# A change to a kernel

A Trainium2 kernel in raw Bass. Each change is traced through the code before it is run; then its result is given, and at the end why.

## The inputs

From the reference program:

~~~python
D_MODEL = 2048
BATCH = 1
SEQ = 256
DEPTH = 1
DEC_BATCH = 8
DEC_SEQ = 8
PAST_LEN = 2048
PAGE_SIZE = 128
MIX = D_MODEL
HEAD_DIM = 64
ATT_WIDTH = MIX // 2
N_HEADS = ATT_WIDTH // HEAD_DIM
SSM_WIDTH = MIX // 4
SSM_GROUP = 16
N_SSM_GROUPS = SSM_WIDTH // SSM_GROUP
SSM_STATE = 64
CONV_CH = MIX // 4
CONV_K = 3
ATT_PATTERNS = ((128, 1), (512, 4), (2048, 16))
ATT_SPAN = 128
ATT_BLOCK = 128
ATT_MAX_WINDOW = 2048
D_FF = -(-8 * D_MODEL // (3 * 256)) * 256
IN_COLS = 3 * ATT_WIDTH + SSM_WIDTH + 3 * CONV_CH
SPLITS = (ATT_WIDTH, 2 * ATT_WIDTH, 3 * ATT_WIDTH, 3 * ATT_WIDTH + SSM_WIDTH,
          3 * ATT_WIDTH + SSM_WIDTH + CONV_CH, 3 * ATT_WIDTH + SSM_WIDTH + 2 * CONV_CH)
DT_MIN = 0.001
DT_MAX = 0.1
RMS_EPS = 1e-6
NEG = -1e30
kernel_name = 'hymba_s5_shortconv_dilated_swa_step'
~~~

The reference program's inputs, by name, type and shape:

~~~text
x_prompt: float32 [1, 256, 2048]
x_sample: float32 [8, 8, 2048]
cache_kv: float32 [1, 8, 2048, 2, 16, 64]
state_conv: float32 [1, 8, 2, 512]
state_ssm_re: float32 [1, 8, 32, 64]
state_ssm_im: float32 [1, 8, 32, 64]
g_mix_norm: float32 [1, 2048]
w_in: float32 [1, 2048, 5120]
ssm_a_re: float32 [1, 32, 64]
ssm_a_im: float32 [1, 32, 64]
ssm_log_dt: float32 [1, 32]
ssm_b_re: float32 [1, 32, 64, 16]
ssm_b_im: float32 [1, 32, 64, 16]
ssm_c_re: float32 [1, 32, 16, 64]
ssm_c_im: float32 [1, 32, 16, 64]
ssm_d: float32 [1, 32, 16]
ssm_w_glu: float32 [1, 512, 512]
ssm_b_glu: float32 [1, 512]
conv_w: float32 [1, 3, 512]
g_out: float32 [1, 2048]
w_out: float32 [1, 2048, 2048]
g_ffn_norm: float32 [1, 2048]
w_gate: float32 [1, 2048, 5632]
w_up: float32 [1, 2048, 5632]
w_down: float32 [1, 5632, 2048]
g_final: float32 [2048]
~~~

## The kernel

This version passes the check below. Parts that the changes do not touch are left out, as marked.

~~~python
import math
from contextlib import ExitStack
import concourse.bass as bass
import numpy as np
from concourse import mybir
ALU = mybir.AluOpType
ACT = mybir.ActivationFunctionType
AX = mybir.AxisListType
F32 = mybir.dt.float32
F32R = mybir.dt.float32r
I32 = mybir.dt.int32
ds = bass.ds
P = 128
D_MODEL, SEQ, DEC_BATCH, DEC_SEQ, PAST_LEN = 2048, 256, 8, 8, 2048
NT = SEQ + DEC_BATCH * DEC_SEQ
# ... lines 16 to 28 left out
SCALE = HEAD_DIM ** -0.5
PATTERNS = ((128, 1), (512, 4), (2048, 16))
ZH, ZGB, ZGC, ZU, ZQ, ZK, ZV = 0, 4, 8, 12, 16, 24, 32
NF = 8
# ... lines 33 to 37 left out
KEYS = KEYS_OLD + 512
KEY_TILES = KEYS // P
KQ = KEYS // 4
KW = KQ + 32
KU = 2 * P
KN = KEYS // KU
KS = 4
K_PARTS = ((0, 3), (3, KN))
NP = len(K_PARTS)
# ... lines 47 to 49 left out
UNIT = 1024
# ... lines 51 to 60 left out
LATE_SLOTS = (57, 61)
LATE = len(LATE_SLOTS)
SCAN0, SCAN1, SCAN2, SCAN_END = 24, 36, 43, 65
PAIRED = 6
# ... lines 65 to 68 left out
TURN, VALUES, OUTPUT = 6, 7, 12
# ... lines 70 to 88 left out
        at = 8 * (DEC_BATCH - 1) - 32 * j
# ... lines 90 to 103 left out
V_MIX, V_OUT, V_FFN, V_FIN, V_D, V_GLU, V_CW = 0, 16, 32, 48, 64, 68, 72
V_ARE, V_AIM, V_DT = 84, 100, 116
V_END = 132
# ... lines 107 to 114 left out
        self.eng, self.sem, self.done, self.it, self.per = eng, sem, 0, None, 0
    def value(self):
        return self.done if self.it is None else self.it * self.per + self.done
    def __call__(self, ins, wait=True):
# ... lines 119 to 123 left out
        self.it, self.per, self.start = it, per, self.done
# ... lines 125 to 127 left out
        self.it = None
def build(nc, a, o):
    with ExitStack() as ctx:
        base = (nc.sbuf_base + 63) // 64 * 64
        def at(name, shape, dt=F32, offset=None):
# ... lines 133 to 136 left out
            def take(self, name, shape, dt=F32):
                t = at(name, shape, dt, self.pos)
                self.pos += (4 * int(np.prod(shape[1:])) + 31) // 32 * 32
                assert self.pos <= self.end, (name, self.pos, self.end)
                return t
        TILE = NT * 4
# ... lines 143 to 145 left out
        END = H0 + 112640
        ZEND = H0 + ZT * TILE
        assert base + END <= nc.sbuf_usable_end
        keep = Region(0, X0)
        ident = keep.take("ident", [P, P])
        ones = keep.take("ones", [P, P])
        vec = keep.take("vec", [P, V_END])
# ... lines 153 to 159 left out
        rsum = keep.take("rsum", [P, DEC_BATCH])
# ... lines 161 to 168 left out
        xs = scan_place.take("xs", [P, 2, NT])
# ... lines 170 to 191 left out
        xs_odd = at("xs_odd", [P, 2, NT], F32, H0 + ZH * TILE)
        osb_late = at("osb_late", [P, LATE, 2 * P], F32, H0 + ZH * TILE)
# ... lines 194 to 198 left out
        ptk_late = [at("ptk_late0", [P, 4, 32], F32, H0 + ZH * TILE + 16 * P), powers_place.take("ptk_late1", [P, 4, 32])]
        ah = at("ah", [P, 2 * NC, NT], F32R, H0 + ZK * TILE)
        al = at("al", [P, 2 * NC, NT], F32R, H0 + ZV * TILE)
        upper = Region(ZEND, END)
        kv = upper.take("kv", [P, KV_ROOM])
        hb_more = upper.take("hb_more", [P, 2, NT])
        sall = upper.take("sall", [P, 4, KW])
        ptk = upper.take("ptk", [P, 4, KW])
        qst = upper.take("qst", [P, 2, NF, 32])
        mask = upper.take("mask", [P, KQ])
        mask_new = upper.take("mask_new", [P, NEW_W])
# ... lines 210 to 217 stand in the diff
        ho = upper.take("ho", [P, 2, ST, STEP1])
        wglu = at("wglu", [P, NC, SSM_WIDTH], F32, static)
        cu = at("cu", [P, NC, CL], F32, static)
# ... lines 221 to 225 left out
        params = Region(early.end, early.end + 16 * KW)
# ... lines 227 to 237 left out
        ps = ctx.enter_context(nc.psum_tensor("ps", [P, 8, 512], F32))
        names = """vec_in ident_in halo_in b_in mask_in pmask_in c_in h0_in glu_in
        state_stored k_stored v_stored conv_stored stored
        ones_set sq_ready sq_added sq_used pool_sq var_ready root_ready rstd_step rstd_ready m_hi m_lo
# ... lines 242 to 249 stand in the diff
        a_hi a_lo a_gain u_turned hb_pair
        conv_taps cu_ready conv_kept conv_done m_ready pool_step dve_step
# ... lines 252 to 254 left out
        S = {n: ctx.enter_context(nc.semaphore(n)) for n in names}
# ... lines 256 to 259 left out
        GEMMS = {"gu": (a["w_gu"], N_IN + N_OUT, D_FF // 512, U_IN, 2),
# ... lines 261 to 289 left out
        def scan_parts(s):
            return [(i, part) for i in range(ST) for part in range(5) if scan_slot(i, part) == s]
# ... lines 292 to 298 stand in the diff
            r, odd = divmod(s - PROMPT0, 2)
            return [r] if 0 <= r < NF and odd == step else []
        GLU0 = PROMPT0 + 5
        def turn_order(r):
            return (0, 1)
        def fills(s):
# ... lines 305 to 313 stand in the diff
                middle.append((5, ("glu", s - GLU0)))
            if s == SUM_SSM:
                middle.append((5, ("sum", 1)))
            if s == SUM_CONV:
                middle.append((5, ("sum", 2)))
            for b in batches(s, OUTPUT):
                if b >= LATE:
# ... lines 321 to 327 stand in the diff
                end.append((5, ("po", r)))
            for r in prompt_pair(s, 1):
                end += [(6, ("ppt", r, 0)), (7, ("ppt", r, 1)), (5, ("vs", r))]
# ... lines 331 to 342 stand in the diff
            here = [("k", b, NP * i + part) for i in range(KS) for b in batches(s, i) for part in range(NP)]
            here += [("v", b, j) for b in range(DEC_BATCH) for j in range(KEY_TILES) if value_slot(b, j) == s]
# ... lines 345 to 392 left out
        def _(sy):
            def unit(u):
                if raw_last(u) is not None:
                    sy.wait_ge(S["w_lo"], RAW + raw_last(u) + 1)
                if u >= RAW_TO and raw_place(u) == RAW - 1:
                    sy.wait_ge(S["v_used"], KEY_TILES * DEC_BATCH)
                sy.dma_start(raw[:, raw_place(u), :], weight(u)).then_inc(RAW_IN[raw_place(u)], 16)
            def load_kv(n):
# ... lines 401 to 403 left out
                for kind in ("k", "v"):
                    before = [m for m in range(KV_DONE[n] + 1) if KV_ORDER[m][0] == kind]
                    if before:
                        _, b, i = KV_ORDER[before[-1]]
                        if kind == "k":
                            sy.wait_ge(S["k_used"], KS * b + i // NP + 1)
                        else:
                            sy.wait_ge(S["v_used"], KEY_TILES * b + i + 1)
# ... lines 412 to 414 left out
                if kind == "k":
                    c0, c1 = K_PARTS[i % NP]
                    src = a["ck"][KN * b + c0:KN * b + c1, :, 512 * (i // NP):512 * (i // NP) + 512].rearrange("c p n -> p c n")
                    sy.dma_start(kv_place(n).rearrange("p (c n) -> p c n", n=512), src).then_inc(KV_IN[n % KV], 16)
                else:
                    sy.dma_start(kv_place(n), a["cv"][KEY_TILES * b + i, :, :]).then_inc(KV_IN[n % KV], 16)
            def load_x(c):
                sy.dma_start(x1[:, 4 * c:4 * c + 4, :], a["xt"][:, 4 * c:4 * c + 4, :]).then_inc(S[f"x_back{c}"], 16)
            def at_slot(s):
                if s == 4:
                    sy.dma_start(ident[:], a["consts"][:, 0:P]).then_inc(S["ident_in"], 16)
                    sy.dma_start(halo[:, :, 2:], a["halo"]).then_inc(S["halo_in"], 16)
                    sy.dma_start(bmat[:], a["ssm_b"]).then_inc(S["b_in"], 16)
                if s == 8:
                    sy.dma_start(cmat[:], a["ssm_c"]).then_inc(S["c_in"], 16)
                    sy.dma_start(h0[:], a["state"]).then_inc(S["h0_in"], 16)
                    sy.dma_start(mask[:], a["consts"][:, C_PAST:C_NEW]).then_inc(S["mask_in"], 16)
                    sy.dma_start(mask_new[:], a["consts"][:, C_NEW:C_PROMPT]).then_inc(S["mask_in"], 16)
                if s == 15:
                    sy.wait_ge(S["z_done"], 4)
                    for h in range(2):
                        sy.dma_start(zr[64 * h:64 * h + 64], z[64 - 64 * h:128 - 64 * h, ZU:ZU + NC, :]).then_inc(S["u_turned"], 16)
                if s == PROMPT0 + 4:
                    sy.wait_ge(S["z_done"], 20)
                    sy.dma_start(o["kv"][:, 0:NF, :], z[:, ZK:ZV, :]).then_inc(S["k_stored"], 16)
                if s == PROMPT0 + 8:
                    sy.wait_ge(S["z_done"], 28)
                    sy.dma_start(o["kv"][:, NF:2 * NF, :], z[:, ZV:ZT, :]).then_inc(S["v_stored"], 16)
# ... lines 443 to 466 left out
            sy.dma_start(vec[:], a["vecs"]).then_inc(S["vec_in"], 16)
            sy.dma_start(x1[:, 0, :], a["xt"][:, 0, :]).then_inc(S["x_tile"], 16)
            half = slice(UNIT // 2, UNIT)
            sy.dma_start(raw[:, 0, half], weight(0)[:, half]).then_inc(RAW_IN[0], 16)
            sy.dma_start(x1[:, 1, :], a["xt"][:, 1, :]).then_inc(S["x_in0"], 16)
            for j in range(1, U_IN):
                sy.dma_start(x1[:, 2 * j:2 * j + 2, :], a["xt"][:, 2 * j:2 * j + 2, :]).then_inc(S[f"x_in{j}"], 16)
                if j == 1:
                    for kk in range(2):
                        half = slice(512 * kk, 512 * kk + 512)
                        sy.dma_start(raw[:, 1, half], weight(1)[:, half]).then_inc((S["half_next"], RAW_IN[1])[kk], 16)
# ... lines 478 to 487 left out
            def weights(which):
                src, first, pairs, units, _ = GEMMS[which]
# ... lines 490 to 507 left out
        def _(act):
# ... lines 509 to 515 left out
            def gained_high(first, c, n=4):
                for i in range(n * c, n * c + n):
                    act.activation(xh[:, i, :], x1[:, i, :], ACT.Copy, scale=vec[:, first + i:first + i + 1]).then_inc(S["m_hi"], 1)
# ... lines 519 to 521 left out
            def high(u):
                act.wait_ge(RAW_IN[raw_place(u)], 16 * raw_count(u))
                act.wait_ge(S["unit_done"], u + 1)
                act.activation(whi[:, u % SPL, :], raw[:, raw_place(u), :], ACT.Copy).then_inc(S["w_hi"], 1)
# ... lines 526 to 532 left out
            def decays(i):
                if i:
                    act.wait_ge(S["x_scan"], i)
                act.activation(dec[:], keep_m[:], ACT.Copy, scale=decay[:, i:i + 1]).then_inc(S["dec_ready"], 1)
            def mixed_high(first, tile):
                for c in range(NC):
                    act.wait_ge(S["m_ready"], (0 if first == ZU else NC) + c + 1)
                    act.activation(xh[:, tile + c, :], z[:, first + c, :], ACT.Copy).then_inc(S["m_hi"], 1)
            def queries(b):
                if b >= 2:
                    act.wait_ge(S["k_used"], KS * (b - 1))
                if b == 0:
                    act.wait_ge(S["q_zero"], 1)
                    act.wait_ge(S["z_done"], 12)
                for e in range(2):
                    h = slice(64 * e, 64 * e + 64)
                    for i in range(2):
                        act.activation(qst[h, b % 2, i:NF:2, 16 * i + 8 * e:16 * i + 8 * e + 8],
                                       z[h, ZQ + i:ZQ + NF:2, SEQ + 8 * b:SEQ + 8 * b + 8], ACT.Copy).then_inc(S["q_ready"], 1)
            def spread_maxima(b):
                act.wait_ge(S["s_max"], b + 1)
                for j in range(4):
                    act.activation(quads[0:32, j, :], smax[32 * j:32 * j + 32, 0:4], ACT.Copy).then_inc(S["s_spread"], 1)
            def spread_bias(b):
# ... lines 557 to 570 stand in the diff
            def move_output(b):
                act.wait_ge(S["o_turned"], TURNS.index(b) + 1)
                bank = 7 if b < LATE else 4
                for e in range(2):
                    for i in range(2):
                        src = ps[64 * e:64 * e + 64, bank, P * i:P * i + P].rearrange("p (c n) -> p c n", n=32)
                        act.activation(z[64 * e:64 * e + 64, ZQ + i:ZQ + NF:2, SEQ + 8 * b:SEQ + 8 * b + 8],
                                       src[:, :, 16 * i + 8 * e:16 * i + 8 * e + 8], ACT.Copy).then_inc(S["o_moved"], 1)
            def prompt_exponents(r):
                act.wait_ge(S["ps_max"], r + 1)
                for e in range(2):
                    for t, (lo, hi) in enumerate(((0, P), (P, 3 * P))):
                        n = 2 * e + t
                        act.activation(sp[:, e, lo:hi], sp[:, e, lo:hi], ACT.Exp, bias=pmax[:, 1, n:n + 1],
                                       scale=SCALE, accum_out=pmax[:, 2, n:n + 1]).then_inc(S["pp_exp"], 1)
            def prompt_probabilities(r):
                for n, e in enumerate(turn_order(r)):
# ... lines 588 to 590 left out
                    act.activation(ptp[:, e], ps[:, 6 + e, 0:3 * P], ACT.Copy).then_inc(S["ppt_moved"], 1)
            def att_high(i):
# ... lines 593 to 597 left out
                act.activation(ah[:, i, 0:SEQ], z[:, ZQ + i, 0:SEQ], ACT.Copy, scale=vec[:, gain:gain + 1]).then_inc(S["a_hi"], 1)
            half = slice(0, UNIT // 2)
            act.dma_start(raw[:, 0, half], weight(0)[:, half]).then_inc(S["half_in"], 16)
            act.wait_ge(S["vec_in"], 16)
            act.activation(rtmp[:, 0:1], vec[:, 0:1], ACT.Copy)
            for u in range(2):
# ... lines 604 to 606 left out
                for kk in range(2):
                    half = slice(512 * kk, 512 * kk + 512)
                    if u == 0 and kk == 1:
                        act.wait_ge(S["x_in0"], 16)
                        act.wait_ge(S["x_first"], 1)
                        act.activation(xh[:, 1, :], x1[:, 1, :], ACT.Copy, scale=vec[:, V_MIX + 1:V_MIX + 2]).then_inc(S["m_hi"], 2)
                    act.wait_ge((S[("half_in", "half_next")[u]], RAW_IN[u])[kk], 16)
                    act.activation(whi[:, u, half], raw[:, u, half], ACT.Copy).then_inc(S[("hi_first", "w_hi")[kk]], 1)
            x_high(2)
            for s in range(SLOTS):
# ... lines 617 to 619 left out
                if s == GLU0 - 1:
                    act.wait_ge(S["y_acc"], NC)
                    for c in range(NC):
                        act.activation(z[:, ZU + c, :], z[:, ZU + c, :], ACT.Gelu_apprx_tanh).then_inc(S["y_glu"], 1)
                if GLU0 <= s < GLU0 + NC:
                    c = s - GLU0
                    act.wait_ge(S["glu_done"], c + 1)
                    act.activation(ysig[:, c, :], ps[:, 5, 0:NT], ACT.Sigmoid, bias=vec[:, V_GLU + c:V_GLU + c + 1]) \
                        .then_inc(S["glu_sig"], 1)
                for r in prompt_pair(s, 0):
# ... lines 630 to 639 stand in the diff
                    act.wait_ge(S["unit_done"], SPL + N_IN - 2)
                    mixed_high(ZU, 8)
                if s == SCAN0 - 1:
# ... lines 643 to 654 left out
                if s == SUM_SSM - 1:
                    act.wait_ge(S["y_gated"], NC)
                    act.activation(sqs[:], z[:, ZU:ZU + NC, :], ACT.Square).then_inc(S["sq_ready"], 1)
# ... lines 658 to 662 left out
                if ATT0 <= s < ATT0 + 2 * NC:
                    att_high(s - ATT0)
                if s in (ATT0 + 3, ATT0 + 4):
# ... lines 666 to 674 stand in the diff
                for r in prompt_pair(s, 1):
                    prompt_probabilities(r)
                    act.wait_ge(S["vs_done"], r + 1)
                    act.activation(vs[:].rearrange("p a n -> p (a n)"), ps[:, 5, 0:2 * P], ACT.Copy).then_inc(S["vs_moved"], 1)
                if s == VN_SLOT:
# ... lines 680 to 686 stand in the diff
                if s == SAMPLE_SLOT:
                    act.wait_ge(S["o_moved"], 4 * DEC_BATCH)
                    act.activation(sqa[:, :, SEQ:NT], z[:, ZQ:ZQ + NF, SEQ:NT], ACT.Square).then_inc(S["sq_ready"], 1)
                if s == SAMPLE_SLOT + 1:
                    act.wait_ge(S["a_gain"], 1)
                    act.activation(ah[:, :, SEQ:NT], zg[:], ACT.Copy).then_inc(S["a_hi"], 1)
                for b in batches(s, -1):
                    queries(b)
                for b in batches(s, 4):
                    spread_maxima(b)
                    spread_bias(b)
# ... lines 698 to 703 stand in the diff
                    if i > 1 and scan_slot(i - 2, 4) + 1 == s:
                        sample_tables(i)
            def new_x(c):
# ... lines 707 to 717 left out
            def split(which, it, j):
# ... lines 719 to 721 left out
                act.activation(whi[:, j % SPL, :], raw[:, j % RAW, :], ACT.Copy).then_inc(S["w_hi"], 1)
# ... lines 723 to 725 left out
            def h_high(it):
                act.wait_ge(S["h_ready"], it + 1)
                act.activation(hh[:, ds(it * 4, 4), :], hm[:, ds(it * 4, 4), :], ACT.Copy).then_inc(S["h_hi"], 1)
# ... lines 729 to 749 left out
            def final_gain(tiles):
                for i in tiles:
                    gain = V_FIN + i
                    act.activation(yout[:, i, :], x1[:, i, :], ACT.Copy, scale=vec[:, gain:gain + 1]).then_inc(S["y_gain"], 1)
# ... lines 754 to 779 left out
            act.activation(rstd[:], ps[:, 4, 0:NT], ACT.Copy).then_inc(S["rstd_copied"], 1)
# ... lines 781 to 785 left out
        def _(dve):
# ... lines 787 to 792 left out
            def variance(bank, tiles, sums):
                dve.wait_ge(S["sq_used"], sums)
                v.tensor_scalar(var[:], ps[:, bank, 0:NT], 1.0 / (P * tiles), EPS, ALU.mult, ALU.add).then_inc(S["var_ready"], 1)
# ... lines 796 to 823 left out
            def evict(u, n):
# ... lines 825 to 829 left out
                bank = first_bank(group) + n
                if u < N_IN:
# ... lines 832 to 835 left out
                    v.tensor_tensor(z[:, 4 * BLOCKS[group] + n, :], ps[:, bank, 0:NT], rstd[:], ALU.mult).then_inc(S["z_done"], 1)
                else:
# ... lines 838 to 840 left out
                    v.tensor_tensor(x1[:, 4 * c + n, :], ps[:, bank, 0:NT], x1[:, 4 * c + n, :], ALU.add).then_inc(S["x_done"], 1)
            def mask_scores(b, i):
                if i == 0:
                    if b:
                        dve.wait_ge(S["p_turned"], b)
                    else:
# ... lines 847 to 853 stand in the diff
                own = slice(32 * (b // 4), 32 * (b // 4) + 32)
                at = 8 * (DEC_BATCH - 1 - b)
                valid = mask_new[own, at:at + 32].rearrange("p (a n) -> p a n", a=1).to_broadcast([32, 4, 32])
# ... lines 857 to 863 stand in the diff
                v.tensor_tensor(smax[own, 0:4], smax[own, 0:4], smax[own, 4:8], ALU.max).then_inc(S["s_max"], 1)
            def maxima(b):
                dve.wait_ge(S["s_spread"], 4 * b + 4)
                v.tensor_reduce(sbias[0:32, 4:8], quads[0:32].rearrange("p j g -> p g j"), AX.X, ALU.max).then_inc(S["s_top"], 1)
            def no_new(quadrants):
                for q in quadrants:
                    step(v.memset(sall[q, :, KQ:KW], NEG))
            def turn_probabilities(b):
                dve.wait_ge(S["p_exp"], 4 * b + 4)
                if b:
                    dve.wait_ge(S["v_used"], KEY_TILES * b)
                if b < LATE:
                    if b == 0:
                        dve.wait_ge(S["x_rot"], PAIRED)
                    step(v.transpose(ptk_late[b][:], sall[:, :, KQ:KW]), wait=False)
                v.transpose(ptk[:].rearrange("p a n -> p (a n)"), sall[:].rearrange("p a n -> p (a n)")).then_inc(S["p_turned"], 1)
                dve.wait_ge(S["p_turned"], b + 1)
# ... lines 881 to 895 stand in the diff
                    dve.wait_ge(S["x_rot"], i + 1)
                    step(v.tensor_tensor(tm[:, 0], tm[:, 0], tm[:, 3], ALU.add), wait=False)
# ... lines 898 to 923 left out
            def input_sums():
                dve.wait_ge(S["dve_step"], step.value())
                v.tensor_tensor(bmat[:, 0], btmp[:, 0], btmp[:, 1], ALU.subtract).then_inc(S["bt_ready"], 1)
                turned, re_, im_ = (x.rearrange("p (t h s) n -> p h t (s n)", h=2, s=2) for x in (bmat[:, 1], btmp[:, 2], btmp[:, 3]))
                for h in range(2):
# ... lines 929 to 935 stand in the diff
                    dve.wait_ge(S["pmask_in"], 16)
                    dve.wait_ge(S["state_done"], ST)
                else:
                    dve.wait_ge(S["ppt_done"], 2 * r)
                for e in range(2):
                    dve.wait_ge(S["ps_done"], 2 * r + e + 1)
                    for t, (lo, hi) in enumerate(((0, P), (P, 3 * P))):
                        n = 2 * e + t
                        v.tensor_tensor_reduce(out=sp[:, e, lo:hi], in0=ps[:, 6 + e, lo:hi], in1=pmask[:, lo:hi], scale=1.0, scalar=-3e38,
                                               op0=ALU.add, op1=ALU.max, accum_out=pmax[:, 0, n:n + 1]).then_inc(S["ps_masked"], 1)
# ... lines 946 to 971 left out
            for u in range(2):
                if u == 1:
                    gained_low(V_MIX, 0, 1, 2)
                for kk in range(2):
                    half = slice(512 * kk, 512 * kk + 512)
                    if u == 0 and kk == 0:
                        dve.wait_ge(S["x_tile"], 16)
                        v.tensor_scalar(xh[:, 0, :], x1[:, 0, :], vec[:, V_MIX:V_MIX + 1], None, ALU.mult).then_inc(S["x_first"], 1)
# ... lines 980 to 988 left out
            for s in range(SLOTS):
# ... lines 990 to 1033 left out
                if s == 2:
                    dve.wait_ge(S["den_ready"], 1)
                    v.reciprocal(par[:, 10, :], par[:, 10, :]).then_inc(S["den_turned"], 1)
# ... lines 1037 to 1039 left out
                if s == 12:
                    dve.wait_ge(S["c_in"], 16)
                    v.tensor_scalar(cmat[:, 1], cmat[:, 1], -1.0, None, ALU.mult).then_inc(S["c_ready"], 1)
# ... lines 1043 to 1046 left out
                if s == BT_SLOT:
                    for i in range(2):
                        dve.wait_ge(S["bt_done"], i + 1)
                        v.tensor_copy(bt[:, i].rearrange("p c n -> p (c n)"), ps[:, 6 + i, :]).then_inc(S["bt_moved"], 1)
                for n, (at, src) in enumerate(((SUM_SSM - 1, sqs), (SUM_CONV - 1, sqc))):
                    if s == at:
                        dve.wait_ge(S["sq_ready"], 5 + n)
                        step(v.tensor_tensor(src[:, 0:2], src[:, 2:4], src[:, 0:2], ALU.add))
                        v.tensor_tensor(src[:, 0], src[:, 1], src[:, 0], ALU.add).then_inc(S["sq_paired"], 1)
# ... lines 1056 to 1075 left out
                if s == SAMPLE_SLOT:
                    dve.wait_ge(S["o_moved"], 4 * DEC_BATCH)
                    gains = vec[:, V_OUT + 4:V_OUT + 4 + NF].rearrange("p (f n) -> p f n", n=1).to_broadcast([P, NF, NT - SEQ])
                    v.tensor_tensor(zg[:], z[:, ZQ:ZQ + NF, sample], gains, ALU.mult).then_inc(S["a_gain"], 1)
                if s == SAMPLE_SLOT + 2:
                    dve.wait_ge(S["a_hi"], NF + 1)
                    v.tensor_tensor(al[:, :, sample], zg[:], ah[:, :, sample].bitcast(F32), ALU.subtract).then_inc(S["a_lo"], 1)
                    dve.wait_ge(S["sq_ready"], 9)
                    att_sum(4, sample)
                    att_sum(2, sample)
# ... lines 1086 to 1102 stand in the diff
                        dve.wait_ge(S["glu_sig"], NC)
                        v.tensor_tensor(z[:, ZU + c, :], z[:, ZU + c, :], ysig[:, c, :], ALU.mult).then_inc(S["y_gated"], 1)
                if s == SUM_SSM:
                    scales_first(1, rstd_s)
                if s == SUM_SSM + 1:
                    scales_rest(1, rstd_s)
                    normed(ZU, V_OUT + 12, rstd_s)
# ... lines 1110 to 1237 left out
        def _(pool):
# ... lines 1239 to 1267 left out
            g_.memset(qst[:], 0.0).then_inc(S["q_zero"], 1)
            g_.memset(vn[:], 0.0).then_inc(S["vn_zero"], 1)
# ... lines 1270 to 1336 left out
            pool.wait_ge(S["q_zero"], 1)
# ... lines 1338 to 1388 left out
            def add_squares(src, chunks, ready):
# ... lines 1390 to 1393 left out
                g_.tensor_tensor(src[:, 0, :], src[:, 1, :], src[:, 0, :], ALU.add).then_inc(S["sq_added"], 1)
# ... lines 1395 to 1400 left out
        def _(pe):
            t_ = nc.tensor
            pe.sem_inc(S["unit_done"], SPL)
            def sums(src, tiles, bank):
                for n, i in enumerate(tiles):
                    last = t_.matmul(ps[:, bank, 0:NT], ones[:], src[:, i, :], start=(n == 0), stop=(n == len(tiles) - 1))
                last.then_inc(S["sq_used"], 1)
            def fill(bank, *key):
                name, value = BEFORE[bank, key]
                pe.wait_ge(S[name], value)
            def project(i):
                if i == 0:
# ... lines 1413 to 1445 stand in the diff
                    pe.wait_ge(KV_IN[n % KV], 16 * (n // KV + 1))
# ... lines 1447 to 1462 stand in the diff
                                     start=start, stop=stop, tile_position=(0, 32 * g))
                return last
            def values(b, j):
                if j == 0:
                    fill(4, "av", b)
                    pe.wait_ge(S["p_turned"], b + 1)
                if j == KEY_TILES - 1 and b >= LATE:
                    pe.wait_ge(S["vn_moved"], 2)
                    weigh(4, ptk[:, :, KQ:KW], vn, False, False)
# ... lines 1472 to 1481 stand in the diff
                for i in range(2):
                    last = t_.transpose(ps[:, bank, P * i:P * i + P], src[:, P * i:P * i + P], ident[:])
                last.then_inc(S["o_turned"], 1)
            def prompt_scores(r):
                for rows, keys in ((slice(0, P), slice(0, P)), (slice(P, SEQ), slice(0, SEQ))):
                    for e in range(2):
                        if rows.start == 0:
                            fill(6 + e, "ps", r, e)
                        h = slice(64 * e, 64 * e + 64)
                        last = t_.matmul(ps[:, 6 + e, rows.start:rows.start + keys.stop], z[h, ZQ + r, rows], z[h, ZK + r, keys], start=True, stop=True)
# ... lines 1492 to 1522 left out
            def middle(s):
# ... lines 1524 to 1535 left out
                if s == SUM_SSM:
                    fill(5, "sum", 1)
                    pe.wait_ge(S["sq_paired"], 1)
                    sums(sqs, [0], 5)
                if s == SUM_CONV:
                    fill(5, "sum", 2)
# ... lines 1542 to 1547 stand in the diff
                for b in range(DEC_BATCH):
# ... lines 1549 to 1557 stand in the diff
                    prompt_values(r)
                    turn_prompt(r)
                if s == BT_SLOT:
                    pe.wait_ge(S["bt_ready"], 3)
                    pe.wait_ge(S["ident_in"], 16)
                    for i in range(2):
                        fill(6 + i, "bt", i)
                        for c in range(NC):
                            last = t_.transpose(ps[:, 6 + i, P * c:P * c + P], bmat[:, i, 4 * c:4 * c + 4, :].rearrange("p s n -> p (s n)"), ident[:])
# ... lines 1567 to 1584 stand in the diff
            def inner_unit(u, j, b0):
                pe.wait_ge(S["w_hi"], u + 1)
                for src in (whi, wlo):
                    if src is wlo:
# ... lines 1589 to 1698 left out
            pe.wait_ge(S["o_moved"], 4 * DEC_BATCH)
# ... lines 1700 to 1829 left out
~~~

## The check

Each version is built for the chip and then run in the instruction-level simulator with its race detector on. The run must end, and the outputs must be finite and agree with the reference within bounds. A version can fail by a data race, a semaphore race, a deadlock, NaN or inf, wrong values, a read of memory that it has not written, or a refusal by the build. The simulator fills memory that was never written with NaN and refuses most reads of bytes that still belong to an earlier tile. The race detector takes semaphore waits and drains, with what follows from them, as order. Queue order serves between TensorE's matmuls and transposes, except in the row-tile case below; on another engine it does not order a compute instruction's write after an earlier compute instruction's read, whatever the distance. It also counts as data races, when nothing orders them, two engines on one PSUM bank and 32-partition quadrant, reads included; two matmuls from different row tiles of one tiling mode into one bank and quadrant; and two Pool instructions in which different Q7 cores both read or both write the same 16 partitions, the cores being counted from each operand's start partition. A wait on an engine's compute instruction covers its earlier compute instructions. Most reads of SBUF or PSUM bytes last written under another tensor's name are refused, padding included.

## Change 1, to the kernel above

~~~diff
--- before.py
+++ after.py
@@ -210,8 +210,9 @@
         vn = upper.take("vn", [P, ATT_WIDTH])
         osb = upper.take("osb", [P, 2 * P])
         quads = upper.take("quads", [P, 4, 4])
-        psums = upper.take("psums", [P, DEC_BATCH, 4])
-        fold = upper.take("fold", [P, 32])
+        psums = upper.take("psums", [P, 2, 4])
+        sums_at = upper.take("sums_at", [P, 4, 4])
+        sums_all = upper.take("sums_all", [P, 4])
         static = upper.pos
         bt = upper.take("bt", [P, 2, NC, P])
         cmat = upper.take("cmat", [P, 2, ST, 32])
@@ -242,8 +243,8 @@
         x_tile half_in half_next warmed hi_first lo_first cf_ready sq_joined sq_paired roots_ready rstd_spread rstd_copied
         w_hi w_lo unit_done bank_done z_done x_done free0 free1 x_att
         den_ready den_turned sin_ready sin_done bt_ready bt_done bt_moved c_ready early_done keep_ready
-        q_zero q_ready k_used s_masked s_max s_spread s_top s_bias p_exp p_turned new_masked fold_ready vn_zero
-        p_sums s_sum v_used vn_done vn_moved
+        q_zero q_ready k_used s_masked s_max s_spread s_top s_bias p_exp p_turned new_masked vn_zero
+        p_sums s_sum s_inv v_used vn_done vn_moved
         o_scaled o_turned o_moved late_done late_added
         vs_done vs_moved ps_done ps_masked ps_max pp_exp pp_norm ppt_done ppt_moved po_done po_moved
         tab_ready tab_copied dec_ready x_proj x_moved x_rot x_scan ssm_h c_done y_acc state_done y_glu glu_done glu_sig y_gated
@@ -292,7 +293,11 @@
         def projected(s):
             return [i for i in range(ST) if scan_slot(i - (i < PAIRED and i % 2), 0) == s]
         def state_bank(i):
-            return 4 if i < PAIRED and i % 2 else 6
+            if i >= PAIRED:
+                return slice(5, 7)
+            return slice(4, 6) if i % 2 else slice(6, 8)
+        def y_bank(it):
+            return 7 if it in (1, 2) else 5
         def batches(s, step):
             return [b for b in range(DEC_BATCH) if START_OF[b] + step == s]
         def prompt_pair(s, step):
@@ -305,9 +310,9 @@
             middle, end = [], []
             for i in range(ST):
                 if scan_slot(i, 4) + 2 == s and i % 4 == 3:
-                    middle.append((5, ("y", i // 4)))
+                    middle.append((y_bank(i // 4), ("y", i // 4)))
             for i in projected(s):
-                middle += [(state_bank(i), ("x", i)), (state_bank(i) + 1, ("x", i))]
+                middle += [(bank, ("x", i)) for bank in range(8)[state_bank(i)]]
             for r in prompt_pair(s, 0):
                 middle += [(6, ("ps", r, 0)), (7, ("ps", r, 1))]
             if GLU0 <= s < GLU0 + NC:
@@ -321,7 +326,7 @@
                     end.append((4, ("turn", b)))
             for step in range(KS):
                 for b in batches(s, step):
-                    end.append((6, ("score", b, step)))
+                    end.append((7, ("score", b, step)))
             for b in batches(s, VALUES):
                 end.append((4, ("av", b)))
             for r in prompt_pair(s - 2, 0):
@@ -331,12 +336,12 @@
             if s == BT_SLOT:
                 end += [(6, ("bt", 0)), (7, ("bt", 1))]
             if s == VN_SLOT:
-                end.append((7, ("vn", 0)))
+                end.append((6, ("vn", 0)))
             for b in range(LATE):
                 if s == LATE_SLOTS[b]:
-                    end.append((7, ("late", b)))
+                    end.append((6, ("late", b)))
                 if s == LATE_SLOTS[b] + 1:
-                    end.append((7, ("turn", b)))
+                    end.append((6, ("turn", b)))
             return middle, end
         KV_ORDER, KV_SLOT = [], []
         for s in range(SLOTS):
@@ -557,14 +562,24 @@
                 act.wait_ge(S["s_top"], b + 1)
                 for j in range(4):
                     act.activation(sbias[32 * j:32 * j + 32, 0:4], sbias[0:32, 4:8], ACT.Copy, scale=-SCALE).then_inc(S["s_bias"], 1)
+            def spread_sums(b):
+                act.wait_ge(S["p_exp"], 4 * b + 4)
+                if b:
+                    act.wait_ge(S["s_sum"], b)
+                for j in range(4):
+                    act.activation(sums_at[0:32, j, :], psums[32 * j:32 * j + 32, b % 2, :], ACT.Copy).then_inc(S["p_sums"], 1)
+            def deal_sums(b):
+                act.wait_ge(S["s_sum"], b + 1)
+                for g in range(4):
+                    act.activation(rsum[32 * g:32 * g + 32, b:b + 1], sums_all[0:32, g:g + 1], ACT.Copy).then_inc(S["s_inv"], 1)
             def exponent(b, groups):
                 act.wait_ge(S["s_bias"], 4 * b + 4)
                 for g in groups:
                     act.activation(sall[:, g, :], sall[:, g, :], ACT.Exp, bias=sbias[:, g:g + 1], scale=SCALE,
-                                   accum_out=psums[:, b, g:g + 1]).then_inc(S["p_exp"], 1)
+                                   accum_out=psums[:, b % 2, g:g + 1]).then_inc(S["p_exp"], 1)
             def scale_output(b):
                 act.wait_ge(S["v_used"], KEY_TILES * (b + 1))
-                act.wait_ge(S["s_sum"], b + 1)
+                act.wait_ge(S["s_inv"], 4 * b + 4)
                 if b > LATE:
                     act.wait_ge(S["o_turned"], TURNS.index(b - 1) + 1)
                 act.activation(osb_late[:, b, :] if b < LATE else osb[:], ps[:, 4, 0:2 * P], ACT.Copy, scale=rsum[:, b:b + 1]).then_inc(S["o_scaled"], 1)
@@ -630,10 +645,9 @@
                     prompt_exponents(r)
                 for i in projected(s):
                     act.wait_ge(S["x_proj"], i + 1)
-                    bank = state_bank(i)
                     if i > 1:
                         act.wait_ge(S["x_rot"], i - 1 if i <= PAIRED else i)
-                    act.activation((xs if bank == 6 else xs_odd)[:], ps[:, bank:bank + 2, 0:NT], ACT.Copy).then_inc(S["x_moved"], 1)
+                    act.activation((xs_odd if i < PAIRED and i % 2 else xs)[:], ps[:, state_bank(i), 0:NT], ACT.Copy).then_inc(S["x_moved"], 1)
                 if s + 3 >= U_IN:
                     high(s + 2)
                 if s == N_IN - 2:
@@ -666,9 +680,10 @@
                     c = s - ATT0 - 3
                     act.activation(sqa[:, 4 * c:4 * c + 4, 0:SEQ], z[:, ZQ + 4 * c:ZQ + 4 * c + 4, 0:SEQ], ACT.Square).then_inc(S["sq_ready"], 1)
                 for b in batches(s, OUTPUT):
-                    scale_output(b)
                     if b >= LATE:
                         move_output(b)
+                for b in batches(s, VALUES + 4):
+                    scale_output(b)
                 for r in prompt_pair(s - 2, 0):
                     act.wait_ge(S["po_done"], r + 1)
                     act.activation(z[:, ZQ + r, 0:SEQ], ps[:, 5, 0:SEQ], ACT.Copy).then_inc(S["po_moved"], 1)
@@ -680,7 +695,7 @@
                     act.wait_ge(S["vn_done"], 1)
                     act.wait_ge(S["vn_zero"], 1)
                     for e in range(2):
-                        act.activation(vn[0:64, 512 * e:512 * e + 512], ps[64 * e:64 * e + 64, 7, :], ACT.Copy).then_inc(S["vn_moved"], 1)
+                        act.activation(vn[0:64, 512 * e:512 * e + 512], ps[64 * e:64 * e + 64, 6, :], ACT.Copy).then_inc(S["vn_moved"], 1)
                 for b in range(LATE):
                     if s == LATE_SLOTS[b] + 1:
                         move_output(b)
@@ -698,6 +713,10 @@
                     exponent(b, (0, 1))
                 for b in batches(s, 5):
                     exponent(b, (2, 3))
+                for b in batches(s, VALUES):
+                    spread_sums(b)
+                for b in batches(s, VALUES + 2):
+                    deal_sums(b)
                 for i in range(ST):
                     if i and scan_slot(i - 1, 2) + 1 == s:
                         decays(i)
@@ -847,7 +866,7 @@
                         dve.wait_ge(S["mask_in"], 32)
                         dve.wait_ge(S["early_done"], 1)
                 dve.wait_ge(S["k_used"], KS * b + i + 1)
-                v.tensor_tensor_reduce(out=sall[:, i, 0:KQ], in0=ps[:, 6, 0:KQ], in1=mask[:], scale=1.0, scalar=-3e38,
+                v.tensor_tensor_reduce(out=sall[:, i, 0:KQ], in0=ps[:, 7, 0:KQ], in1=mask[:], scale=1.0, scalar=-3e38,
                                        op0=ALU.add, op1=ALU.max, accum_out=smax[:, i:i + 1]).then_inc(S["s_masked"], 1)
                 if i < KS - 1:
                     return
@@ -857,7 +876,7 @@
                 fresh = sall[own, :, KQ:KW]
                 if b:
                     dve.wait_ge(S["new_masked"], b)
-                v.tensor_tensor(fresh, ps[own, 6, KQ:KQ + P].rearrange("p (a n) -> p a n", n=32), valid, ALU.add).then_inc(S["new_masked"], 1)
+                v.tensor_tensor(fresh, ps[own, 7, KQ:KQ + P].rearrange("p (a n) -> p a n", n=32), valid, ALU.add).then_inc(S["new_masked"], 1)
                 dve.wait_ge(S["new_masked"], b + 1)
                 step(v.tensor_reduce(smax[own, 4:8], fresh, AX.X, ALU.max))
                 dve.wait_ge(S["s_masked"], KS * b + KS)
@@ -881,15 +900,18 @@
                 if b < DEC_BATCH - 1:
                     no_new((slice(32, 64), slice(64, P)) if b + 1 < 4 else (slice(0, 32), slice(64, P)))
             def inverse_sums(b):
-                dve.wait_ge(S["p_sums"], b + 1)
-                v.reciprocal(rsum[:, b:b + 1], ps[:, 4, 2 * P:2 * P + 1]).then_inc(S["s_sum"], 1)
+                dve.wait_ge(S["p_sums"], 4 * b + 4)
+                if b:
+                    dve.wait_ge(S["s_inv"], 4 * b)
+                step(v.tensor_reduce(sums_all[0:32], sums_at[0:32].rearrange("p j g -> p g j"), AX.X, ALU.add))
+                v.reciprocal(sums_all[0:32], sums_all[0:32]).then_inc(S["s_sum"], 1)
             def scan(i, part):
                 c_, s_ = (tab[:, i % 2, j:j + 1, :].to_broadcast([P, 2, NT]) for j in range(2))
                 if part == 0:
                     dve.wait_ge(S["tab_ready"], i + 1)
                     dve.wait_ge(S["tab_copied"], i + 1)
                     dve.wait_ge(S["x_moved"], i + 1)
-                    x = xs if state_bank(i) == 6 else xs_odd
+                    x = xs_odd if i < PAIRED and i % 2 else xs
                     step(v.tensor_tensor(tm[:, 0:2], x[:], c_, ALU.mult), wait=False)
                     v.tensor_tensor(tm[:, 2:4], x[:], s_, ALU.mult).then_inc(S["x_rot"], 1)
                 if part == 1:
@@ -929,7 +951,7 @@
                     v.tensor_tensor(turned[:, 1 - h], re_[:, h], im_[:, h], ALU.add).then_inc(S["bt_ready"], 1)
             def scan_output(it):
                 dve.wait_ge(S["c_done"], 4 * it + 4)
-                v.scalar_tensor_tensor(out=z[:, ZU + it, :], in0=z[:, ZU + it, :], scalar=vec[:, V_D + it:V_D + it + 1], in1=ps[:, 5, 0:NT],
+                v.scalar_tensor_tensor(out=z[:, ZU + it, :], in0=z[:, ZU + it, :], scalar=vec[:, V_D + it:V_D + it + 1], in1=ps[:, y_bank(it), 0:NT],
                                        op0=ALU.mult, op1=ALU.add).then_inc(S["y_acc"], 1)
             def prompt_masks(r):
                 if r == 0:
@@ -1086,17 +1108,15 @@
                     v.tensor_tensor(sqa[:, 0, sample], sqa[:, 1, sample], sqa[:, 0, sample], ALU.add).then_inc(S["sq_added"], 1)
                 if s == START_OF[0] - 3:
                     dve.wait_ge(S["early_done"], 1)
-                    dve.wait_ge(S["ident_in"], 16)
                     no_new((slice(32, 64), slice(64, P)))
-                    v.tensor_reduce(fold[:], ident[:].rearrange("p (j m) -> p m j", j=4), AX.X, ALU.add).then_inc(S["fold_ready"], 1)
                 for b in batches(s, 4):
                     maxima(b)
-                for b in batches(s, VALUES + 4):
+                for b in batches(s, VALUES + 1):
                     inverse_sums(b)
                 for b in range(LATE):
                     if s == LATE_SLOTS[b]:
                         dve.wait_ge(S["late_done"], b + 1)
-                        v.scalar_tensor_tensor(out=osb_late[:, b, :], in0=ps[:, 7, 0:2 * P], scalar=rsum[:, b:b + 1], in1=osb_late[:, b, :],
+                        v.scalar_tensor_tensor(out=osb_late[:, b, :], in0=ps[:, 6, 0:2 * P], scalar=rsum[:, b:b + 1], in1=osb_late[:, b, :],
                                                op0=ALU.mult, op1=ALU.add).then_inc(S["late_added"], 1)
                 if s == GLU0 + NC - 1:
                     for c in range(NC):
@@ -1413,33 +1433,34 @@
                     pe.wait_ge(S["bt_moved"], 2)
                     pe.wait_ge(S["u_turned"], 32)
                 for plane, src in enumerate((z[:, ZU:ZU + NC, :], zr)):
-                    fill(state_bank(i) + plane, "x", i)
+                    bank = range(8)[state_bank(i)][plane]
+                    fill(bank, "x", i)
                     row = 32 * ((i + 2 * plane) % 4)
                     q = slice(row, row + 32)
-                    last = t_.matmul(ps[:, state_bank(i) + plane, 0:NT], bt[q, plane, i // 4, :], src[q, i // 4, :], start=True, stop=True,
+                    last = t_.matmul(ps[:, bank, 0:NT], bt[q, plane, i // 4, :], src[q, i // 4, :], start=True, stop=True,
                                      tile_position=(row, 0))
                 last.then_inc(S["x_proj"], 1)
             def read_out(i):
                 pe.wait_ge(S["ssm_h"], i + 1)
                 if i == 3:
                     pe.wait_ge(S["c_ready"], 1)
-                fill(5, "y", i // 4)
+                fill(y_bank(i // 4), "y", i // 4)
                 for plane in range(2):
                     for j, h in zip(range(i - 3, i + 1), hbs):
                         q = slice(32 * (j % 4), 32 * (j % 4) + 32)
-                        last = t_.matmul(ps[q, 5, 0:NT], cmat[:, plane, j, :], h[:, plane], start=(plane == 0), stop=(plane == 1),
+                        last = t_.matmul(ps[q, y_bank(i // 4), 0:NT], cmat[:, plane, j, :], h[:, plane], start=(plane == 0), stop=(plane == 1),
                                          tile_position=(0, 32 * (j % 4)))
                 last.then_inc(S["c_done"], 4)
             def scores(b, i):
                 if i == 0:
                     pe.wait_ge(S["q_ready"], 4 * (b + 1))
-                fill(6, "score", b, i)
+                fill(7, "score", b, i)
                 if i == KS - 1:
                     pe.wait_ge(S["z_done"], 20)
                     q = slice(32 * (b // 4), 32 * (b // 4) + 32)
                     for f in range(NF):
                         at = KQ + 32 * (f // 2)
-                        t_.matmul(ps[q, 6, at:at + 32], qst[:, b % 2, f, :], z[:, ZK + f, SEQ + 32 * (b // 4):SEQ + 32 * (b // 4) + 32],
+                        t_.matmul(ps[q, 7, at:at + 32], qst[:, b % 2, f, :], z[:, ZK + f, SEQ + 32 * (b // 4):SEQ + 32 * (b // 4) + 32],
                                   start=(f % 2 == 0), stop=(f % 2 == 1), tile_position=(0, 32 * (b // 4)))
                 for part, (c0, c1) in enumerate(K_PARTS):
                     n = KV_AT["k", b, NP * i + part]
@@ -1447,16 +1468,9 @@
                     keys = kv_place(n).rearrange("p (c h t j n) -> p c h t j n", h=2, t=2, j=4, n=32)
                     for half in range(2):
                         for j in range(4):
-                            last = t_.matmul(ps[32 * j:32 * j + 32, 6, 64 * c0:64 * c1], qst[:, b % 2, 2 * i + half, :],
+                            last = t_.matmul(ps[32 * j:32 * j + 32, 7, 64 * c0:64 * c1], qst[:, b % 2, 2 * i + half, :],
                                              keys[:, :, half, :, j, :], start=(half == 0), stop=(half == 1), tile_position=(0, 32 * j))
                 last.then_inc(S["k_used"], 1)
-            def sum_probabilities(b):
-                pe.wait_ge(S["fold_ready"], 1)
-                pe.wait_ge(S["p_exp"], 4 * b + 4)
-                for g in range(4):
-                    last = t_.matmul(ps[32 * g:32 * g + 32, 4, 2 * P:2 * P + 1], fold[:], psums[:, b, g:g + 1], start=True, stop=True,
-                                     tile_position=(0, 32 * g))
-                last.then_inc(S["p_sums"], 1)
             def weigh(bank, turned, vals, start, stop):
                 for g in range(4):
                     last = t_.matmul(ps[32 * g:32 * g + 32, bank, 0:2 * P], turned[:, g, :], vals[:, 2 * P * g:2 * P * g + 2 * P],
@@ -1472,10 +1486,8 @@
                 n = KV_AT["v", b, j]
                 pe.wait_ge(KV_IN[n % KV], 16 * (n // KV + 1))
                 weigh(4, ptk[:, :, 32 * j:32 * j + 32], kv_place(n), j == 0, j == KEY_TILES - 1).then_inc(S["v_used"], 1)
-                if j == KEY_TILES - 1:
-                    sum_probabilities(b)
             def turn_output(b):
-                bank, src = (4, osb) if b >= LATE else (7, osb_late[:, b, :])
+                bank, src = (4, osb) if b >= LATE else (6, osb_late[:, b, :])
                 if b >= LATE:
                     pe.wait_ge(S["o_scaled"], b + 1)
                 fill(bank, "turn", b)
@@ -1542,6 +1554,9 @@
                     pe.wait_ge(S["sq_paired"], 2)
                     sums(sqc, [0], 5)
             def end(s):
+                for b in batches(s, OUTPUT):
+                    if b >= LATE:
+                        turn_output(b)
                 for step in range(KS):
                     for b in batches(s, step):
                         scores(b, step)
@@ -1549,9 +1564,6 @@
                     for j in range(KEY_TILES):
                         if value_slot(b, j) == s:
                             values(b, j)
-                for b in batches(s, OUTPUT):
-                    if b >= LATE:
-                        turn_output(b)
                 for r in prompt_pair(s - 2, 0):
                     prompt_output(r)
                 for r in prompt_pair(s, 1):
@@ -1567,18 +1579,18 @@
                         last.then_inc(S["bt_done"], 1)
                 if s == VN_SLOT:
                     pe.wait_ge(S["z_done"], 28)
-                    fill(7, "vn", 0)
+                    fill(6, "vn", 0)
                     for i in range(4):
                         for e in range(2):
-                            last = t_.matmul(ps[64 * e:64 * e + 64, 7, P * i:P * i + P], z[:, ZV + 4 * e + i, SEQ:NT], ident[:], start=True, stop=True,
+                            last = t_.matmul(ps[64 * e:64 * e + 64, 6, P * i:P * i + P], z[:, ZV + 4 * e + i, SEQ:NT], ident[:], start=True, stop=True,
                                              tile_position=(0, 64 * e))
                     last.then_inc(S["vn_done"], 1)
                 for b in range(LATE):
                     if s == LATE_SLOTS[b]:
-                        fill(7, "late", b)
+                        fill(6, "late", b)
                         pe.wait_ge(S["vn_moved"], 2)
                         pe.wait_ge(S["p_turned"], b + 1)
-                        weigh(7, ptk_late[b], vn, True, True).then_inc(S["late_done"], 1)
+                        weigh(6, ptk_late[b], vn, True, True).then_inc(S["late_done"], 1)
                     if s == LATE_SLOTS[b] + 1:
                         pe.wait_ge(S["late_added"], b + 1)
                         turn_output(b)
~~~

### Trace

1. Hunks in order.
- Buffers: `psums` shrinks to `[P, 2, 4]`, `fold` goes, `sums_at` and `sums_all` arrive.
- Semaphores: `fold_ready` goes, `s_inv` arrives.
- `state_bank` becomes slices: 5:7 for i >= 6, 4:6 for odd i < 6, 6:8 for even i < 6. `y_bank` gives 7 for it 1 and 2, else 5.
- Fill table: y and x follow the new banks, score moves 6 -> 7, vn, late and the late turn move 7 -> 6.
- ACT: `spread_sums`, `deal_sums`, `psums[:, b % 2]`, and `scale_output` on `s_inv`, called at VALUES + 4.
- ACT: x move through the slice; vn read from bank 6.
- DVE: masks read bank 7, `inverse_sums` reduces in SBUF, x tile choice is by i, scan output uses `y_bank`, late add reads bank 6, fold is removed.
- PE: x, y, scores, vn, late and turn use the new banks; `sum_probabilities` goes; the turn of b >= LATE is issued before scores and values.

2. Space. The change is -128 B (psums 128 -> 32 is -96, fold -128, sums_at +64, sums_all +32). Rounding to 32 B holds for each, so the static region starts 128 B lower. No growth.

3. Denominator chain, b = 0. The four `p_exp` increments write `psums[:, 0, 0:4]`. `spread_sums(0)` waits `p_exp` >= 4 and copies partitions 32j..32j+31 to `sums_at[0:32, j, :]`, raising `p_sums` to 4. DVE waits `4 * b + 4` = 4, and reduces over j into `sums_all[0:32]`, shape [32, 4]. The reciprocal follows through `step(...)`, whose default is `wait=True`; its body is left out. `s_sum` becomes 1. `deal_sums(0)` waits 1 and writes `rsum[32g.., 0:1]` from column g, `s_inv` 4. `scale_output(0)` waits `s_inv` >= 4. Rows 0..31 hold the query row and column g the head group, which is what the fold matmul produced. Values agree.

4. Reuse in that chain. Does `spread_sums(1)` overwrite `sums_at` early? It waits `s_sum` >= 1, after the reduce. Does `inverse_sums(1)` overwrite `sums_all` while it is dealt? It waits `s_inv` >= 4. For `psums[:, 0]` rewritten by `exponent(2)`: that waits `s_bias` 12, whose copies wait `s_top` 3, from DVE `maxima(2)` at START_OF[2] + 4. `inverse_sums(0)`, at START_OF[0] + 8, stands earlier on DVE where starts are at least 4 apart over two batches, and it waited `p_sums` 4. The starts are left out, though a batch spends four slots on scores alone. Closed to that extent.

5. DVE's late add reads `rsum[:, b]`, now written by ACT. For b = 0, `inverse_sums(1)` waits `s_inv` >= 4 if it comes before slot 57. Besides, PE's late matmul waits `vn_moved` >= 2, an increment on ACT's compute instructions, and a wait on those covers the engine's earlier compute instructions. For b = 1 at slot 61, `w_hi` waits on PE give a similar path through `late_done`, since `high(s + 2)` is issued each slot on ACT.

6. Removed waits. `sum_probabilities` waited `fold_ready` and `p_exp`; `values` still waits `p_turned`, which follows `p_exp` on DVE. The dropped `ident_in` wait on DVE belonged to the fold read. PE's BT_SLOT waits `ident_in` itself.

7. x projections. For i = 6, plane 0 goes to `range(8)[5:7][0]` = 5 and plane 1 to 6; ACT reads `ps[:, slice(5, 7), 0:NT]`. For i = 1, banks 4 and 5 go to `xs_odd`; for i = 0, 6 and 7 to `xs`. DVE uses the same test. Producer and reader agree, and fills are listed for both banks.

8. y. PE writes `y_bank(i // 4)`, DVE reads `y_bank(it)`: 5, 7, 7, 5. Consistent.

9. Scores. PE writes bank 7 columns 0:KQ and KQ on; DVE `mask_scores` reads `ps[:, 7, 0:KQ]` and `ps[own, 7, KQ:KQ + P]`. Fill `(7, ("score", b, step))`. Consistent. vn: PE writes bank 6, ACT reads `ps[64 * e:64 * e + 64, 6, :]`. Consistent.

10. Late outputs. PE: `weigh(6, ptk_late[b], vn, True, True)`; DVE adds `ps[:, 6, 0:2 * P]`. One slot later (58 and 62) `turn_output(b)` picks `(6, osb_late[:, b, :])` and transposes into bank 6, then increments `o_turned`. Who reads it? `move_output(b)`, which stands after the ACT hunk's span and before the next one: `bank = 7 if b < LATE else 4`. No hunk touches this line. For b = 0 and 1, ACT reads `ps[64 * e:..., 7, P * i:P * i + P]`, while the transposed output sits in bank 6.

11. What holds bank 7 then? It is now the score bank: the newest write to its columns 0:256 is some batch's scores, or an x, y or prompt product. So `z[.., ZQ.., SEQ + 8b..]` for batches 0 and 1 receives raw scores. The values are wrong on any schedule.

12. Is that read also unordered with another engine? ACT waits only `o_turned`, which covers PE's scores of slot 58, issued before the turn in `end(58)`. The next `scores(b, i)` does `fill(7, "score", b, i)`. The fill table lists the late turn under bank 6, so nothing makes that fill wait for `o_moved` of batch 0. DVE's `mask_scores` waits `k_used` alone and reads bank 7 in all quadrants. ACT reading bank 7 beside DVE reading it, or beside PE writing it, is a bank conflict; the Trainium skill's PSUM page says any two of those engines in the same bank and quadrant collide, two reads included.

13. Could other waits order them? PE's unit 61 waits for a `w_hi` that ACT issues after slot 58, so that closes only accesses a couple of slots later. Scores and masks in slots 58 and 59, and 62 and 63, stay open. START_OF is left out. The printed facts bound it: fresh keys need `z_done` 20, fresh values `z_done` 28 just before slot 57, and batches 0 and 1 finish their cached values before that. Six more batches follow, each with four score slots on bank 7, so a score near 58 or 62 is very likely.

14. Order of the b >= LATE turn. In the fill table's `end` list it stands first, before scores and "av"; PE now issues it first too. `scale_output` one slot earlier, START + 11, waits `v_used` and `s_inv`, both raised before the turn. No cycle seen.

15. Weighing. The stale `bank = 7` in `move_output` gives wrong data on every schedule. The same read meets DVE's or PE's use of bank 7 with no wait between them, which the race detector should report at about slot 58, before outputs are compared. A data race is the forecast; wrong values would be the result only if no bank 7 user fell near those slots.

Verdict before the run: it fails with a data race (chance of passing: 3 in 100).

### Result

The version failed with a data race.

~~~text
PsumBankConflict: PSUM bank conflict (core 0): Activation READ(ps) and the earlier DVE READ(ps) both use PSUM bank 7, partitions 0-31, and nothing orders them: the earlier instruction is DVE instruction #353 and engine Activation is only synchronized with DVE instructions through #345.
Prior Instruction I-3633 : DVE TensorScalarPtr wait:S[c_done]>=12 out=[dt.float32@z_87_set+4480:[[12800, 128], [1, 320]]] in=[dt.float32@z_87_set+4480:[[12800, 128], [1, 320]], dt.float32@vec_51_set+66:[[132, 128], [1, 1]], dt.float32@ps_set+3584:[[4096, 128], [1, 320]]] op0=AluOpType.mult reverse0=False op1=AluOpType.add reverse1=False apply_transpose=False is_tensor_scalar_addr=False is_scalar_tensor_tensor=True is_tensor_tensor_scan=False negate_second_output=False  update:S[y_acc]++1
Current Instruction I-1881 : ACT Activation wait:S[o_turned]>=1 out=[dt.float32@z_87_set+5376:[[12800, 64], [640, 4], [1, 8]]] in=[dt.float32@ps_set+3584:[[4096, 64], [32, 4], [1, 8]], 0, 1, 0] func=ActivationFunctionType.Copy  update:S[o_moved]++1
~~~

## Trying a fix

Step 10 found this fault: the ACT instruction with `o_turned` >= 1 is `move_output(0)`, still on `bank = 7 if b < LATE else 4`. The earlier DVE read, waiting `c_done` >= 12, is `scan_output(2)` on `y_bank(2)` = 7. The turned output lies in bank 6, whose fills follow it.

~~~diff
--- before.py
+++ after.py
@@ -586,5 +586,5 @@
             def move_output(b):
                 act.wait_ge(S["o_turned"], TURNS.index(b) + 1)
-                bank = 7 if b < LATE else 4
+                bank = 6 if b < LATE else 4
                 for e in range(2):
                     for i in range(2):
~~~

ACT then reads the bank that `turn_output` writes, and the fill table already lists the late and turn uses under bank 6, so later x and prompt fills there should wait for `o_moved`. No space or count changes. The remaining risk is a second fault the first one hid: bank 7 shared by y and scores, `rsum` read by DVE after ACT writes it, or the shortened `psums`. Other printed bank numbers agree, which favours a pass. Chance of passing: 77 in 100.

The patched version passed the check.

The run confirms that the one-line patch is enough for this check; the patched version was not run on a chip. The patch cures the fault, adds no wait and gives up no part of the change. Returning the late turn to bank 7, in `turn_output` and its fill entry, would be another place, but would undo part of the change. That later fills on bank 6 wait for `o_moved` rests on left-out lines.

## Why change 1 failed

One PSUM bank and quadrant used by two engines needs order, reads included. The rule comes from the Trainium skill's PSUM page and the check. Before the change the turn's `fill` was on bank 7, the bank `move_output` read, and scan output read bank 5.

A chip would be harmed. Batches 0 and 1 would receive foreign bank 7 data whatever the timing (not run), and the unordered reads could collide.

The trace in hindsight. The verdict was right; step 10 decided it. Step 12 is false in "DVE's `mask_scores` waits `k_used` alone": for i = 0 it also waits `p_turned`, or for b = 0 `mask_in` and `early_done`. Steps 12 and 13 looked to scores and masks for the partner; the reported one is scan output, which step 11 had only touched as "an x, y or prompt product". Step 13 guessed at `START_OF`, and step 5 at the order of `deal_sums` and `VN_SLOT`, both left out. Step 13 also counts the scores of slots 58 and 62 as open. They are not: PE issues them before the late turn in `end(s)`, so the wait on `o_turned` covers them. Step 4 is false at its edge: with starts exactly 4 apart over two batches, `maxima(2)` and `inverse_sums(0)` fall in one slot and DVE issues `maxima(2)` first, so for `inverse_sums(0)` to stand earlier the distance must be more than 4. Step 11's "receives raw scores" is narrower than its own list: the data could as well be a y product. The result settles that a bank 7 user does fall unordered near that read. The patched version has neither that race nor the wrong values of step 11.

To carry over. When a change moves PSUM products to other banks, check for each product the writer, the fill-table entry and every reader, including helper functions that stand between hunks and choose the bank by a literal.
